# A change to a kernel

A Trainium2 kernel in raw Bass. Each change is traced through the code before it is run; then its result is given, and at the end why.

## The inputs

From the reference program:

~~~python
D_MODEL = 1024
BATCH = 1
SEQ = 256
DEPTH = 2
N_HEADS = 8
HEAD_DIM = 64
N_KV = 2
HPG = N_HEADS // N_KV
ROT_DIM = HEAD_DIM // 4
ROPE_THETA = 500000.0
CMP_LEN = 32
CMP_STRIDE = 16
SLC_LEN = 64
SLC_TOPN = 16
WINDOW = 512
Q_BLOCK = 128
SLC_Q_CHUNK = 64
SCALE = HEAD_DIM ** -0.5
NEG = -1e30
FORCE_INIT = 1e6
FORCE_LOCAL = 2e6
POOL_GROUPS = 4
POOL_WINDOWS = (2, 4, 8, 16)
POOL_WIDTH = 512
POOL_GW = POOL_WIDTH // POOL_GROUPS
ATT_WIDTH = N_HEADS * HEAD_DIM
KV_WIDTH = 3 * 2 * N_KV * HEAD_DIM
GATE_NSA = 3 * N_HEADS
MERGE_GATES = 2 * D_MODEL
IN_WIDTH = ATT_WIDTH + KV_WIDTH + GATE_NSA + POOL_WIDTH + MERGE_GATES
SPLITS = (ATT_WIDTH, ATT_WIDTH + KV_WIDTH, ATT_WIDTH + KV_WIDTH + GATE_NSA,
          ATT_WIDTH + KV_WIDTH + GATE_NSA + POOL_WIDTH)
PEER_HEADS = 8
N_KEYS = 128
N_EXPERTS = N_KEYS * N_KEYS
PEER_TOPK = 16
PEER_DK = 128
PEER_CHUNK = 128
DN_ALPHA = (2 * DEPTH) ** 0.25
DN_BETA = (8 * DEPTH) ** -0.25
LN_EPS = 1e-5
def setup_inputs(seed: int = 0) -> dict:
    key = jax.random.key(seed)
    ks = jax.random.split(key, 20)
    f32 = jnp.float32
    nrm = lambda k, shp, sc: jax.random.normal(k, shp, f32) * sc
    return {
        'x': nrm(ks[0], (BATCH, SEQ, D_MODEL), 1.0),
        'c': nrm(ks[1], (BATCH, D_MODEL), 1.0),
        'w_ada': nrm(ks[2], (DEPTH, D_MODEL, 6 * D_MODEL), D_MODEL ** -0.5),
        'b_ada': nrm(ks[3], (DEPTH, 6 * D_MODEL), 0.02),
        'w_in': nrm(ks[4], (DEPTH, D_MODEL, IN_WIDTH), D_MODEL ** -0.5),
        'cmp_pe': nrm(ks[5], (DEPTH, 2, CMP_LEN, HEAD_DIM), 0.02),
        'cmp_w1': nrm(ks[6], (DEPTH, 2, CMP_LEN * HEAD_DIM, HEAD_DIM), (CMP_LEN * HEAD_DIM) ** -0.5),
        'cmp_w2': nrm(ks[7], (DEPTH, 2, HEAD_DIM, HEAD_DIM), HEAD_DIM ** -0.5),
        'w_pool': nrm(ks[8], (DEPTH, POOL_GROUPS, POOL_GW, POOL_GW), POOL_GW ** -0.5),
        'pool_scale': 1.0 + nrm(ks[9], (DEPTH, POOL_WIDTH), 0.02),
        'w_lift': nrm(ks[10], (DEPTH, 2, ATT_WIDTH, D_MODEL), ATT_WIDTH ** -0.5),
        'w_o': nrm(ks[11], (DEPTH, D_MODEL, D_MODEL), D_MODEL ** -0.5 * DN_BETA),
        'ln_g': 1.0 + nrm(ks[12], (DEPTH, 2, D_MODEL), 0.02),
        'ln_b': nrm(ks[13], (DEPTH, 2, D_MODEL), 0.02),
        'peer_wq': nrm(ks[14], (DEPTH, D_MODEL, PEER_HEADS * PEER_DK), D_MODEL ** -0.5),
        'peer_keys': nrm(ks[15], (DEPTH, PEER_HEADS, 2, N_KEYS, PEER_DK // 2), (PEER_DK // 2) ** -0.5),
        'peer_u': nrm(ks[16], (DEPTH, N_EXPERTS, D_MODEL), D_MODEL ** -0.5),
        'peer_v': nrm(ks[17], (DEPTH, N_EXPERTS, D_MODEL), (PEER_HEADS * PEER_TOPK) ** -0.5 * DN_BETA),
    }
def setup_inputs(seed=0):
    import zlib
    import numpy as np
    out = dict(_drawn_inputs(seed))
    spreads = {}
    factors = {'b_ada': 6.347,
     'cmp_pe': 26.477,
     'pool_scale': 8.0,
     'peer_wq': 3.019,
     'peer_keys': 3.016,
     'peer_u': 3.426,
     'peer_v': 3.04}
    for name, (base, spread) in spreads.items():
        noise = np.random.default_rng([zlib.crc32(name.encode()), seed]).standard_normal(out[name].shape)
        drawn = base * np.exp(spread * noise) if base else spread * noise
        out[name] = jnp.asarray(drawn.astype(out[name].dtype))
    for name, factor in factors.items():
        out[name] = (out[name] * factor).astype(out[name].dtype)
    return out
~~~

## The kernel

This version passes the check below. Parts that the changes do not touch are left out, as marked.

~~~python
import concourse.bass as bass
from concourse import mybir
import numpy as np
F32 = mybir.dt.float32
F32R = mybir.dt.float32r
BF16 = mybir.dt.bfloat16
U32 = mybir.dt.uint32
ACT = mybir.ActivationFunctionType
ALU = mybir.AluOpType
AX = mybir.AxisListType.X
P = 128
D = 1024
T = 256
L = 2
KT = D // P
TT = T // P
HEADS, HD, GROUPS = 8, 64, 2
# ... lines 18 to 21 left out
ROT = HD // 4
POOL_G = 4
POOL_W = (2, 4, 8, 16)
PAD = 16
PH, NK, TOPK = 8, 128, 16
SCALE = HD ** -0.5
# ... lines 28 to 30 left out
RING = 4
ADA = 6 * KT
ADA_PRE = 2 * KT
ADA_LATE = ADA - ADA_PRE
LATE_RING = 3
N_PRE = L * ADA_PRE
S_PROJ = 31
S_LIFT = S_PROJ
S_OUT = S_LIFT + KT
S_QUERY = S_OUT + KT
S_KEYS = S_QUERY + PH
# ... lines 42 to 50 stand in the diff
M_CMASK = M_CROPE + 2 * CP
M_ANY = M_CMASK + TT * CP
M_VSEL = M_ANY + TT
# ... lines 54 to 62 left out
    def __init__(self, nc, name, per_layer, before=0):
        self.sem = nc.alloc_semaphore(name)
        self.per_layer, self.before = per_layer, before
    def at(self, layer, n):
        return layer * self.per_layer + (n + self.before)
def program(nc, stream, late, ln_cols, x_in, c_in, b_ada, pack, ln_gb, const_keep, const_mix, const_bf, out):
# ... lines 69 to 75 left out
    w_hi = keep("w_hi", [RING, D], F32R)
    w_lo = keep("w_lo", [RING, D], F32R)
# ... lines 78 to 81 left out
    kc = keep("kc", [KEEP])
# ... lines 83 to 106 left out
    def mix(name, shape, dtype=F32, at=None):
        n = int(np.prod(shape))
        a = off[0] if at is None else at
        if at is None:
            off[0] += (n + 7) // 8 * 8
        assert a + n <= NK * T, (name, a + n)
        return nc.alloc_sbuf_tensor_at(name, [P] + shape, dtype, offset=big_at + 4 * a), a
    act0_hi, _ = mix("act0_hi", [KT, T], F32R)
    act0_lo, _ = mix("act0_lo", [KT, T], F32R)
    hf, hf_at = mix("hf", [KT, T])
    z_ln, _ = mix("z_ln", [TT, D], at=hf_at)
    opf, _ = mix("opf", [POOL_G, T], at=hf_at)
    mf, _ = mix("mf", [2, T], at=hf_at + POOL_G * T)
    wp, wp_at = mix("wp", [PACK])
    cm, _ = mix("cm", [MIX])
    qk_raw, qk_raw_at = mix("qk_raw", [8, T])
    prod, _ = mix("prod", [2, 2, T], at=qk_raw_at)
    qk, _ = mix("qk", [6, T])
    zpe, zpe_at = mix("zpe", [2, 2, T])
    prob_t, _ = mix("prob_t", [2, 2 * T], at=zpe_at)
    vtok, _ = mix("vtok", [2, T])
    gate3, _ = mix("gate3", [TT, 24])
    pin, _ = mix("pin", [POOL_G, PAD + T])
    psum2, _ = mix("psum2", [2, PAD + T])
    pooled, _ = mix("pooled", [POOL_G, T])
    gab, gab_at = mix("gab", [KT, 2, T])
    hid_k, _ = mix("hid_k", [CP])
    hid_v, _ = mix("hid_v", [HEADS, CP])
    hid_t, _ = mix("hid_t", [2, P], at=hf_at)
    kc_raw, _ = mix("kc_raw", [CP])
    kc_t1, _ = mix("kc_t1", [CP])
    kc_rot, _ = mix("kc_rot", [CP])
    vc_sel, _ = mix("vc_sel", [HPG, P])
    pc, _ = mix("pc", [TT, HEADS, CP])
    pc_m, _ = mix("pc_m", [TT, HEADS])
    pc_t, _ = mix("pc_t", [TT, P])
    prob, _ = mix("prob", [2, 2 * T])
    nmax, _ = mix("nmax", [2 * HEADS, 2])
    rsum, _ = mix("rsum", [2 * HEADS, 2])
    rope_t, _ = mix("rope_t", [2, T])
    g_row, _ = mix("g_row", [D], at=qk_raw_at)
    diag, _ = mix("diag", [KT, P], at=qk_raw_at + D)
    ln_row, _ = mix("ln_row", [2, D], at=gab_at)
    LN_END = (gab_at + 2 * D + T - 1) // T
# ... lines 151 to 157 stand in the diff
    ci, _ = mix("ci", [2 * PH, TOPK], U32, at=r_at + 256)
    ij, _ = mix("ij", [2 * PH, 2, TOPK], U32, at=r_at + 512)
    half_v, _ = mix("half_v", [2, TOPK], at=r_at + 1024)
    work, _ = mix("work", [2, NK], at=r_at + 1056)
    cand, _ = mix("cand", [TOPK, TOPK], at=r_at + 1312)
    cand2, _ = mix("cand2", [TOPK, TOPK], at=r_at + 1568)
    ab, _ = mix("ab", [2, TOPK], U32, at=r_at + 1824)
    onehot, _ = mix("onehot", [2, TOPK, TOPK], at=r_at + 1856)
    rsm, _ = mix("rsm", [2 * PH], at=r_at + 2368)
    work_s, _ = mix("work_s", [2, NK], at=r_at + 2384)
    sv_s, _ = mix("sv_s", [TOPK], at=r_at + 2640)
    ci_s, _ = mix("ci_s", [TOPK], U32, at=r_at + 2656)
    ij_s, _ = mix("ij_s", [2, TOPK], U32, at=r_at + 2672)
    ij_f, _ = mix("ij_f", [2, TOPK], at=r_at + 2704)
    c_tmp, _ = mix("c_tmp", [D], at=0)
    bf_stage, _ = mix("bf_stage", [2 * P], at=D)
    assert top[0] <= big_at and big_at + 4 * NK * T <= nc.sbuf_usable_end, (big_at, nc.sbuf_usable_end)
    ps = nc.alloc_psum_tensor("ps", [P, 8, 512], F32)
    ident, perm = kc[:, K_IDENT:K_IDENT + P], kc[:, K_PERM:K_PERM + P]
    iota, ones = kc[:, K_IOTA:K_IOTA + P], kc[:, K_ONES:K_ONES + P]
    zeros = kc[:, K_PERM + ROT:K_PERM + ROT + PAD]
# ... lines 179 to 190 left out
    def sig(name, per_layer, before=0):
        return Signal(nc, name, per_layer, before)
    raw_loaded = [sig(f"raw_loaded{r}", 16 * SLOTS // RING, 16 * N_PRE // RING) for r in range(RING)]
    lo_ready = [sig(f"lo_ready{r}", SLOTS // RING, N_PRE // RING + 1) for r in range(RING)]
# ... lines 195 to 197 left out
    hi_ready = sig("hi_ready", SLOTS)
    slot_used = sig("slot_used", SLOTS, RING)
# ... lines 200 to 209 left out
    proj_out = sig("proj_out", S_PROJ)
# ... lines 211 to 247 left out
    var_ready = sig("var_ready", 4)
    std_ready = sig("std_ready", 4)
    shift_ready = sig("shift_ready", 4)
# ... lines 251 to 256 stand in the diff
    sel_shift = sig("sel_shift", 1)
    sel_exp = sig("sel_exp", 1)
    routed = sig("routed", 1)
# ... lines 260 to 265 left out
    gates_applied = sig("gates_applied", T // 4)
    g_hi_out = sig("g_hi_out", NK // 4)
    g_ready = sig("g_ready", NK // 4, 1)
# ... lines 269 to 274 stand in the diff
            sp.dma_start(c_silu[:], c_in.to_broadcast([P, D])).then_inc(start_loaded.sem, 16)
            sp.dma_start(kc[:], const_keep).then_inc(start_loaded.sem, 16)
            sp.dma_start(bf_stage[:], const_bf).then_inc(start_loaded.sem, 16)
# ... lines 278 to 280 left out
            with sp.Fori(0, (N_PRE + L * SLOTS) // RING + 1) as j:
                for r in range(RING):
                    sp.wait_ge(lo_ready[r].sem, j + 1)
# ... lines 284 to 288 left out
        def _(pool):
            def lo(l, j):
                r = RING - 1
                pool.wait_ge(hi_ready.sem, hi_ready.at(l, RING * j + RING))
                pool.tensor_tensor(w_lo[:, r, :], raw[:, r, :], w_hi[:, r, :].bitcast(F32), ALU.subtract).then_inc(lo_ready[r].sem, 1)
            def load_late(l, i):
                r = i % LATE_RING
                if i >= LATE_RING:
                    pool.wait_ge(late_used.sem, late_used.at(l, i - LATE_RING + 1))
                pool.nop()
                pool.dma_start(late_sb[:, r, :], late[l, i]).then_inc(late_loaded[r].sem, 16)
            def pooling(l, g):
                pool.wait_ge(proj_out.sem, proj_out.at(l, 12 + g))
# ... lines 302 to 312 left out
            def load_rows(l, which):
                for k in range(2):
                    pool.dma_start(ln_row[:, k, :], ln_gb[l, 2 * which + k].to_broadcast([P, D])).then_inc(ln_loaded.sem, 16)
            def finish(l, which):
# ... lines 317 to 321 left out
                for t in range(TT):
# ... lines 323 to 325 left out
            lo(0, 0)
            with pool.Fori(0, L) as l:
                pool.wait_ge(g_ready.sem, g_ready.at(l, 0))
                pool.tensor_tensor(pin[:, :, 0:PAD], zeros.unsqueeze(1).to_broadcast([P, POOL_G, PAD]),
                                   zeros.unsqueeze(1).to_broadcast([P, POOL_G, PAD]), ALU.mult)
# ... lines 331 to 333 left out
                for s in range(S_UP):
                    if s and s % RING == 0:
                        lo(l, s // RING)
                    if s == LATE_AT - 1:
# ... lines 338 to 345 stand in the diff
                        pooling(l, (13, 14, 15, 17).index(s))
                    if s == S_LIFT + KT + 1:
# ... lines 348 to 358 stand in the diff
                                       sel[:, 1, bass.ds(4 * k, 4)].unsqueeze(2).to_broadcast([P, 4, P]),
                                       ALU.subtract).then_inc(oh2_diff.sem, 1)
                for b in range(4):
                    distance(b, b)
                with pool.Fori(1, T // 16) as i:
# ... lines 364 to 367 left out
                lo(l, S_DOWN // RING)
                pool.dma_start(c_silu[:], c_in.to_broadcast([P, D])).then_inc(c_loaded.sem, 16)
                half = (LN_END + 3) // 4
                with pool.Fori(1, half) as i:
                    lo(l, i + S_DOWN // RING)
                pool.wait_ge(g_ready.sem, g_ready.at(l, half))
# ... lines 374 to 379 left out
        def _(act):
            def hi(l, j, i):
                r = i % RING
                act.wait_ge(raw_loaded[r].sem, raw_loaded[r].at(l, 16 * (j + i // RING + 1)))
                act.wait_ge(slot_used.sem, l * SLOTS + RING * j + (i + 1))
                act.activation(w_hi[:, r, :], raw[:, r, :], ACT.Copy).then_inc(hi_ready.sem, 1)
            def product(l, j, i):
                act.wait_ge(slot_used.sem, slot_used.at(l, RING * j + (i + 1)))
# ... lines 388 to 397 left out
            def norm(l, which, gate_bank):
                act.wait_ge(gate_spread.sem, gate_spread.at(l, which + 1))
                act.copy(g_row[:, 0:512], ps[:, gate_bank, :])
                act.copy(g_row[:, 512:1024], ps[:, gate_bank + 1, :]).then_inc(gate_row.sem, 1)
# ... lines 402 to 408 left out
            def attend(l, n):
# ... lines 410 to 418 left out
                if 1 <= n <= 16:
# ... lines 420 to 424 left out
                    act.copy(prob_t[:, u % 2, 0:w], ps[:, 4 + u % 2, 0:w]).then_inc(pt_out.sem, 1)
                if n in (10, 17):
                    t = n // 16
                    act.wait_ge(pv_done.sem, pv_done.at(l, HEADS * (t + 1)))
                    act.activation(act1_hi[:, 0:HPG, t * P:(t + 1) * P], ps[:, 6 + t, :].rearrange("p (c t) -> p c t", c=HPG),
                                   ACT.Copy).then_inc(o_hi.sem, 1)
# ... lines 431 to 434 left out
            with act.Fori(0, L) as l:
                build_h(l, 0, 2)
                for s in range(S_PROJ):
                    if s:
                        hi(l, 0, s + AHEAD)
                    product(l, 0, s)
                    bank = ps[:, s % 2, 0:T]
# ... lines 442 to 448 stand in the diff
                        if s == 11:
                            act.wait_ge(pads_zero.sem, pads_zero.at(l, 1))
                        a = act.copy(pin[:, s - 11, PAD:], bank)
                    else:
                        if s == 15:
                            act.wait_ge(x_ready.sem, x_ready.at(l, 0))
                        a = act.activation(gab[:, (s - 15) % KT, (s - 15) // KT, :], bank, ACT.Tanh, scale=0.5)
                    a.then_inc(proj_out.sem, 1)
# ... lines 457 to 463 left out
                    if s == 15:
                        act.wait_ge(cmp_turned.sem, cmp_turned.at(l, 1))
                        act.copy(pc_t[:], ps[:, 7, 0:TT * P].rearrange("p (a c) -> p a c", a=TT)).then_inc(cmp_pt.sem, 1)
# ... lines 467 to 470 left out
                for n in range(2):
                    act.wait_ge(pool_mixed.sem, pool_mixed.at(l, n + 1))
                    for g in (2 * n, 2 * n + 1):
                        act.activation(opf[:, g, :], ps[:, 2 + n, (g % 2) * T:(g % 2 + 1) * T], ACT.Copy, scale=pool_sc[:, g:g + 1])
                    act.drain()
                    act.activation(act1_hi[:, 4 + 2 * n:6 + 2 * n, :], opf[:, 2 * n:2 * n + 2, :], ACT.Copy).then_inc(pool_hi.sem, 1)
                for k in range(KT):
                    s = S_LIFT + k
                    hi(l, 0, s + AHEAD)
                    act.wait_ge(merged.sem, merged.at(l, k + 1))
                    act.activation(act0_hi[:, k, :], mf[:, k % 2, :], ACT.Copy).then_inc(merged_hi.sem, 1)
                norm(l, 0, 6)
                for k in range(KT):
                    hi(l, 0, S_OUT + k + AHEAD)
                norm_end(l, 0)
                build_h(l, 1, 2)
                for k in range(PH):
# ... lines 488 to 493 stand in the diff
                    if k < PH - 1:
# ... lines 495 to 502 stand in the diff
                        product(l, i + S_UP // RING, n)
                        act.nop()
# ... lines 505 to 520 stand in the diff
                    act.drain()
                    act.activation(oh2[:, b], oh2[:, b], ACT.Relu, scale=-1.0, bias=1.0).then_inc(oh2_ready.sem, 1)
                with act.Fori(0, T // 16) as i:
# ... lines 524 to 526 left out
                def gated(i, b):
                    act.activation(g_hi[:, b].rearrange("p a t -> p (a t)"),
                                   experts[:, bass.ds(RING * i, RING), :].rearrange("p a t -> p (a t)"), ACT.Copy).then_inc(g_hi_out.sem, 1)
                def down(i, b, more=True):
                    hi(l, i + S_DOWN // RING, AHEAD)
                    if more:
                        gated(i + 1, b)
                    for n in range(1, RING):
                        hi(l, i + S_DOWN // RING, n + AHEAD)
# ... lines 536 to 549 left out
        def _(dve):
            def lo(l, j, i):
                r = i % RING
                if r == RING - 1:
                    return
                dve.wait_ge(hi_ready.sem, hi_ready.at(l, RING * j + (i + 1)))
                dve.tensor_tensor(w_lo[:, r, :], raw[:, r, :], w_hi[:, r, :].bitcast(F32), ALU.subtract).then_inc(lo_ready[r].sem, 1)
# ... lines 557 to 563 left out
            def fold_norm(l, which):
# ... lines 565 to 569 left out
                dve.tensor_tensor(sc, sc, gain, ALU.mult).then_inc(mods_ready.sem, 1)
# ... lines 571 to 575 left out
            def norm(l, which, bank, last_slot):
                dve.wait_ge(gate_row.sem, gate_row.at(l, which + 1))
                dve.wait_ge(x_ready.sem, x_ready.at(l, which))
                dve.wait_ge(slot_used.sem, slot_used.at(l, last_slot + 1))
# ... lines 580 to 593 left out
                def shift(t):
# ... lines 595 to 604 left out
                    dve.scalar_tensor_tensor(nbias[:, t:t + 1], mean, -1.0, r, ALU.mult, ALU.mult).then_inc(shift_ready.sem, 1)
# ... lines 606 to 651 left out
            def late_row(l, i):
                r = i % LATE_RING
                row = late_sb[:, r, :]
                dve.wait_ge(late_loaded[r].sem, late_loaded[r].at(l, 16 * (i // LATE_RING + 1)))
                dve.tensor_tensor_reduce(row, row, c_silu[:], 1.0, 0.0, ALU.mult, ALU.add,
                                         acc_late[:, i:i + 1]).then_inc(late_used.sem, 1)
# ... lines 658 to 662 left out
            dve.drain().then_inc(lo_ready[0].sem, 1)
            dve.drain().then_inc(lo_ready[1].sem, 1)
            dve.drain().then_inc(lo_ready[2].sem, 1)
            dve.drain().then_inc(lo_ready[3].sem, 1)
# ... lines 667 to 669 left out
            dve.drain().then_inc(normed.sem, TT)
            silu(-1)
            for l in range(L):
                with dve.Fori(0, ADA_PRE // RING) as j:
                    for r in range(RING):
                        dve.wait_ge(raw_loaded[r].sem, 16 * j + 16 * (1 + l * ADA_PRE // RING))
                        dve.tensor_tensor_reduce(raw[:, r, :], raw[:, r, :], c_silu[:], 1.0, 0.0, ALU.mult, ALU.add,
                                                 acc4[:, r:r + 1]).then_inc(lo_ready[r].sem, 1)
# ... lines 678 to 684 left out
            for i in range(AHEAD):
                lo(0, 0, i)
            with dve.Fori(0, L) as l:
# ... lines 688 to 690 left out
                build_h(l, 0, act0_hi, act0_lo)
                for s in range(S_PROJ):
                    lo(l, 0, s + AHEAD)
                    if s == 2:
# ... lines 695 to 702 stand in the diff
                        dve.wait_ge(params_loaded.sem, params_loaded.at(l, 16))
                        for a in range(2):
                            dve.wait_ge(proj_out.sem, proj_out.at(l, 7 + a))
                            for h in range(2):
                                d = dve.tensor_tensor(zpe[:, a, h, :].rearrange("p (n c) -> p n c", c=CMP_STRIDE),
                                                      qk_raw[:, 6 + a, :].rearrange("p (n c) -> p n c", c=CMP_STRIDE),
                                                      cmp_pe[:, a, h * CMP_STRIDE:(h + 1) * CMP_STRIDE].unsqueeze(1)
                                                      .to_broadcast([P, T // CMP_STRIDE, CMP_STRIDE]), ALU.add)
                            d.then_inc(zpe_done.sem, 1)
                    if s == 10:
                        dve.wait_ge(cmp_hid_turned.sem, cmp_hid_turned.at(l, 1))
                        dve.tensor_copy(hid_k[:], ps[:, 6, 2 * P:2 * P + CP])
                        dve.tensor_copy(hid_v[:], ps[:, 6, 3 * P:3 * P + CP].unsqueeze(1)
                                        .to_broadcast([P, HEADS, CP])).then_inc(cmp_hid_out.sem, 1)
                    if s == 11:
                        dve.wait_ge(proj_out.sem, proj_out.at(l, 11))
# ... lines 719 to 721 left out
                        dve.tensor_tensor(vc_sel[:], ps[:, 6, P:2 * P].unsqueeze(1).to_broadcast([P, HPG, P]), vsel, ALU.mult).then_inc(cmp_vsel.sem, 1)
# ... lines 723 to 740 left out
                    if s == 15:
# ... lines 742 to 746 left out
                        for t in range(TT):
                            dve.scalar_tensor_tensor(pc_m[:, t, :], pc_m[:, t, :], any_vis[:, t:t + 1],
                                                     gate3[:, t, :].rearrange("p (h b) -> p b h", b=3)[:, 0, :], ALU.mult, ALU.mult)
                        dve.drain()
                        dve.tensor_tensor(pc[:].rearrange("p a h c -> p (a h) c"), pc[:].rearrange("p a h c -> p (a h) c"),
                                          pc_m[:].rearrange("p a h -> p (a h)").unsqueeze(2).to_broadcast([P, TT * HEADS, CP]),
                                          ALU.mult).then_inc(cmp_prob.sem, 1)
# ... lines 754 to 761 left out
                def merge_lo(k):
                    dve.wait_ge(merged_hi.sem, merged_hi.at(l, k + 1))
                    dve.tensor_tensor(act0_lo[:, k, :], mf[:, k % 2, :], act0_hi[:, k, :].bitcast(F32), ALU.subtract).then_inc(merged_ready.sem, 1)
# ... lines 765 to 771 stand in the diff
                    dve.drain()
                    dve.tensor_tensor(mf[:, k % 2, :], prod[:, k % 2, 0, :], prod[:, k % 2, 1, :], ALU.add).then_inc(merged.sem, 1)
                    if k:
# ... lines 775 to 777 left out
                dve.tensor_scalar(mod(2), mod(2), 0.5, None, ALU.mult)
# ... lines 779 to 782 left out
                for k in range(KT):
                    lo(l, 0, S_OUT + k + AHEAD)
                norm(l, 0, 2, S_OUT + KT - 1)
                build_h(l, 1, act1_hi, act1_lo)
                for k in range(PH):
                    lo(l, 0, S_QUERY + k + AHEAD)
# ... lines 789 to 794 stand in the diff
                def best16(vals, idx, src, rest, between):
                    n = len(src)
                    for p in range(n):
# ... lines 798 to 828 left out
                with dve.Fori(16, 24) as i:
                    j = i + S_UP // RING
                    for w in range(2):
# ... lines 832 to 837 left out
                        for h in range(2):
                            dve.tensor_tensor(onehot[:, h], ab[:, h, :].unsqueeze(2).to_broadcast([P, TOPK, TOPK]),
                                              iota[:, 0:TOPK].unsqueeze(1).to_broadcast([P, TOPK, TOPK]), ALU.is_equal)
                        lo(l, j, AHEAD + 2 * w + 1)
                        dve.drain()
                        for h in range(2):
                            dve.tensor_tensor(onehot[:, h], onehot[:, h], ij_f[:, h, :].unsqueeze(1).to_broadcast([P, TOPK, TOPK]), ALU.mult)
                        dve.drain()
                        for h in range(2):
                            dve.tensor_reduce(sel[:, h, bass.ds(TOPK * u, TOPK)], onehot[:, h], AX, ALU.add)
                dve.drain()
# ... lines 849 to 854 stand in the diff
                dve.reciprocal(rsm[:], rsm[:])
# ... lines 856 to 865 stand in the diff
                        d = dve.tensor_scalar(oh1g[:, b, t, :], iota, sel[:, 0, bass.ds(tok, 1)], sel[:, 2, bass.ds(tok, 1)],
                                              ALU.is_equal, ALU.mult)
                    d.then_inc(oh1_ready.sem, 1)
                def apply_gates(k, b):
                    dve.wait_ge(gates_done.sem, gates_done.at(l, k + 1))
                    e = experts[:, :, bass.ds(4 * k, 4)].rearrange("p i t -> p t i")
                    dve.tensor_tensor(e, e, ps[:, 2 + b, :].rearrange("p (t i) -> p t i", t=4), ALU.mult).then_inc(gates_applied.sem, 1)
                for b in range(2):
                    weighted(b, b)
                with dve.Fori(0, T // 8 - 1) as i:
# ... lines 876 to 899 left out
        def _(pe):
            mm = pe.matmul
            def split_ready(l, j, i):
                r = i % RING
                pe.wait_ge(lo_ready[r].sem, lo_ready[r].at(l, j + (i // RING + 1)))
            def turn_x(l, which, banks):
                for t in range(TT):
                    pe.wait_ge(normed.sem, normed.at(l, 2 * which + t - 1))
                    for k in range(KT):
                        m = pe.transpose(ps[:, banks + k // 2, (k % 2) * T + t * P:(k % 2) * T + (t + 1) * P],
                                         x_sb[:, t, k * P:(k + 1) * P], ident)
                        if t == TT - 1 and k % 2:
                            m.then_inc(xt_done.sem, 1)
            def by_features(dst, r, a_hi, a_lo, kts, w_at=0, ready=None):
                n = len(kts)
                for q, k in enumerate(kts):
                    if ready is not None and k % 2 == 0:
                        pe.wait_ge(h_ready.sem, ready + k // 2 + 1)
                    wc = slice((w_at + q) * P, (w_at + q + 1) * P)
                    mm(dst, w_hi[:, r, wc], a_hi[:, k, :], start=(q == 0), stop=False)
# ... lines 920 to 934 stand in the diff
                for k in range(KT):
                    m = mm(ps[:, bank + k // 4, (k % 4) * P:(k % 4 + 1) * P], ones, diag[:, k, :], start=True, stop=True)
                m.then_inc(gate_spread.sem, 1)
            def head(u):
                t, h = u // HEADS, u % HEADS
                return t, h % HPG, h // HPG, (h // HPG) * HD
            def score(l, u):
# ... lines 942 to 945 left out
                for b in range(2):
                    dst = ps[:, 2 + u % 2, b * n:(b + 1) * n]
                    mm(dst, qk[p0:p0 + HD, c, t * P:(t + 1) * P], qk[p0:p0 + HD, 4 + b, 0:n], start=True, stop=False)
                    m = mm(ps[:, 2 + u % 2, b * n + t * P:(b + 1) * n], ident_bf, mask_bf, start=False, stop=True)
# ... lines 950 to 958 left out
            def mix_values(l, u):
                t, c, g, p0 = head(u)
                bank = 6 + t
# ... lines 962 to 967 left out
                for b in range(2):
                    for k in range(t + 1):
                        m = mm(ps[p0:p0 + HD, bank, c * P:(c + 1) * P], vtok[:, b, k * P + g * HD:k * P + (g + 1) * HD],
                               prob_t[:, u % 2, (b * (t + 1) + k) * P:(b * (t + 1) + k + 1) * P], start=False,
                               stop=(u % HEADS == HEADS - 1 and b == 1 and k == t), skip_group_check=True)
                m.then_inc(pv_done.sem, 1)
            pe.drain().then_inc(slot_used.sem, RING)
            pe.wait_ge(start_loaded.sem, 96)
            turn_x(0, 0, 2)
            with pe.Fori(0, L) as l:
                for s in range(S_PROJ):
                    if s >= 15:
                        if s == 15:
                            pe.wait_ge(rope_done.sem, rope_done.at(l, 7))
# ... lines 982 to 994 stand in the diff
                        if c:
                            pe.wait_ge(rope_done.sem, rope_done.at(l, c))
                        mm(ps[:, 7, 0:T], perm, qk_raw[:, c, :], start=True, stop=True).then_inc(perm_done.sem, 1)
                    if s == 8:
                        for a in range(2):
                            pe.wait_ge(zpe_done.sem, zpe_done.at(l, a + 1))
                            for n in range(CMP_LEN):
                                src = zpe[:, a, n // CMP_STRIDE, :].rearrange("p (n c) -> p c n", c=CMP_STRIDE)
                                n0 = n // CMP_STRIDE
                                m = mm(ps[0:N_CMP, 6, a * P:(a + 1) * P], src[:, n % CMP_STRIDE, n0:n0 + N_CMP], cmp_w1[:, a, n, :],
# ... lines 1005 to 1011 left out
                    if s == 10:
                        pe.wait_ge(cmp_hid_out.sem, cmp_hid_out.at(l, 1))
                        mm(ps[:, 6, 2 * CP:3 * CP], cmp_w2[:, 0, :], hid_k[:], start=True, stop=True)
                        mm(ps[:, 6, P:2 * P], hid_v[:].rearrange("p h c -> p (h c)"), cmp_w2[:, 1, :], start=True, stop=True).then_inc(cmp_kv.sem, 1)
                    if s == 11:
                        pe.wait_ge(cmp_kraw.sem, cmp_kraw.at(l, 1))
                        pe.wait_ge(rope_done.sem, rope_done.at(l, 6))
                        mm(ps[:, 7, 0:CP], perm, kc_raw[:], start=True, stop=True).then_inc(perm_done.sem, 1)
# ... lines 1020 to 1047 left out
                for k in range(KT):
                    s = S_LIFT + k
                    split_ready(l, 0, s)
                    if k < 2:
                        pe.wait_ge(proj_out.sem, proj_out.at(l, S_PROJ))
# ... lines 1053 to 1055 left out
                    by_features(ps[:, k % 2, T:2 * T], s % RING, act1_hi, act1_lo, range(4, 8), w_at=4).then_inc(slot_used.sem, 1)
                spread_gate(l, 0, 6)
                for k in range(KT):
# ... lines 1059 to 1061 left out
                    for t in range(TT):
                        tc = slice(t * P, (t + 1) * P)
                        for h in range(2):
                            wc = slice(512 * h, 512 * h + 512)
                            dst = ps[:, 2 + 2 * t + h, :]
                            mm(dst, act0_hi[:, k, tc], w_hi[:, s % RING, wc], start=(k == 0), stop=False)
                            mm(dst, act0_hi[:, k, tc], w_lo[:, s % RING, wc], start=False, stop=False)
                            m = mm(dst, act0_lo[:, k, tc], w_hi[:, s % RING, wc], start=False, stop=(k == KT - 1))
                    m.then_inc(slot_used.sem, 1)
                turn_x(l, 1, 2)
                for k in range(PH):
                    s = S_QUERY + k
                    split_ready(l, 0, s)
                    if k >= 2:
# ... lines 1076 to 1096 stand in the diff
                        split_ready(l, i + S_UP // RING, n)
                        if not (first and n < 2):
# ... lines 1099 to 1105 stand in the diff
                    for t in range(TT):
# ... lines 1107 to 1112 stand in the diff
                    if first:
                        pe.wait_ge(sel_out.sem, sel_out.at(l, 1))
                    else:
                        pe.wait_ge(gates_applied.sem, gates_applied.at(l, k - 1))
                    for t in range(4):
                        m = mm(ps[:, 2 + b % 2, t * P:(t + 1) * P], oh2[:, b, t, :], oh1g[:, b % 2, t, :], start=True, stop=True)
# ... lines 1119 to 1121 left out
                with pe.Fori(1, T // 16) as i:
                    for b in range(4):
                        gates(4 * i + b, b, False)
                def down(i, b, first=False, last=False):
                    pe.wait_ge(g_ready.sem, g_ready.at(l, i + 1))
                    for n in range(RING):
                        split_ready(l, i + S_DOWN // RING, n)
                        for t in range(TT):
                            tc = slice(t * P, (t + 1) * P)
                            for h in range(2):
                                wc = slice(512 * h, 512 * h + 512)
                                dst = ps[:, 4 + 2 * t + h, :]
# ... lines 1134 to 1136 left out
                        m.then_inc(slot_used.sem, 1)
# ... lines 1138 to 1144 left out
def _tables():
# ... lines 1146 to 1148 left out
    half = ROT // 2
# ... lines 1150 to 1165 left out
    mix = np.zeros((P, MIX), f)
# ... lines 1167 to 1232 left out
    before = np.zeros((P, 2 * L, 2, KT), np.float32)
# ... lines 1234 to 1244 left out
    stream, late, before, bias, pack, ln_gb = _layout(*weights)
    keep, mix, bf = _tables()
# ... lines 1247 to 1254 left out
~~~

## The check

Each version is built for the chip and then run in the instruction-level simulator with its race detector on. The run must end, and the outputs must be finite and agree with the reference within bounds. A version can fail by a data race, a semaphore race, a deadlock, NaN or inf, wrong values, a read of memory that it has not written, or a refusal by the build. The simulator fills memory that was never written with NaN and refuses most reads of bytes that still belong to an earlier tile.

## Change 1, to the kernel above

~~~diff
--- before.py
+++ after.py
@@ -42,9 +42,11 @@
 S_UP = S_KEYS + 1
 S_DOWN = S_UP + NK
 SLOTS = S_DOWN + NK
+ROUTE_ROW = 116
 AHEAD = 3
 LATE_AT = 10
-LATE_STEPS = list(range(LATE_AT, LATE_AT + 2 * KT)) + list(range(S_LIFT, S_OUT)) + list(range(S_QUERY, S_KEYS))
+LATE_STEPS = sorted(list(range(LATE_AT, S_PROJ)) + [10, 12, 13]) + list(range(S_QUERY, S_KEYS))
+assert len(LATE_STEPS) == ADA_LATE
 K_IDENT, K_PERM, K_IOTA, K_ONES, KEEP = 0, P, 2 * P, 3 * P, 4 * P
 M_ROPE = 0
 M_CROPE = M_ROPE + 4 * T
@@ -151,7 +153,9 @@
     late_sb, _ = mix("late_sb", [LATE_RING, D], at=wp_at)
     q_hi, _ = mix("q_hi", [PH, T], F32R, at=64 * T)
     q_lo, _ = mix("q_lo", [PH, T], F32R, at=72 * T)
-    r_at = 96 * T
+    kb_hi, _ = mix("kb_hi", [PH, 2 * NK], F32R, at=80 * T)
+    kb_lo, _ = mix("kb_lo", [PH, 2 * NK], F32R, at=88 * T)
+    r_at = (ROUTE_ROW - 2 * PH * 2 * NK // T) * T
     scores, _ = mix("scores", [2 * PH, 2, NK], at=r_at)
     r_at += 2 * PH * 2 * NK
     sv, _ = mix("sv", [2 * PH, TOPK], at=r_at)
@@ -251,6 +255,9 @@
     normed = sig("normed", 4, 2)
     q_hi_out = sig("q_hi_out", PH)
     q_ready = sig("q_ready", PH)
+    kb_zero = sig("kb_zero", 1)
+    kb_hi_out = sig("kb_hi_out", 1)
+    kb_lo_out = sig("kb_lo_out", 1)
     keys_scored = sig("keys_scored", PH - 1)
     scores_out = sig("scores_out", PH)
     gelu_done = sig("gelu_done", NK)
@@ -269,6 +276,8 @@
     stored = sig("stored", 0)
     def mod(j):
         return mods_l[:, j * KT:(j + 1) * KT]
+    def late_rows(s):
+        return [i for i, at in enumerate(LATE_STEPS) if at == s]
     with nc.Block() as block:
         @block.sync
         def _(sp):
@@ -338,8 +347,9 @@
                         pool.wait_ge(cmp_hid.sem, cmp_hid.at(l, 1))
                         for i in range(LATE_RING):
                             load_late(l, i)
-                    if s in LATE_STEPS and LATE_STEPS.index(s) + LATE_RING < ADA_LATE:
-                        load_late(l, LATE_STEPS.index(s) + LATE_RING)
+                    for i in late_rows(s):
+                        if i + LATE_RING < ADA_LATE:
+                            load_late(l, i + LATE_RING)
                     if s == 13:
                         pool.wait_ge(tables_loaded.sem, tables_loaded.at(l, 16))
                     if s in (13, 14, 15, 17):
@@ -348,11 +358,19 @@
                         pool.wait_ge(merged_ready.sem, merged_ready.at(l, KT))
                         pool.nop()
                         load_rows(l, 0)
+                    if s in (S_OUT + 2, S_OUT + 3, S_OUT + 4, S_OUT + 6):
+                        n = (S_OUT + 2, S_OUT + 3, S_OUT + 4, S_OUT + 6).index(s)
+                        z = zeros[:, 0:1].to_broadcast([P, PH * NK])
+                        dst = (kb_hi if n < 2 else kb_lo)[:, (n % 2) * PH // 2:(n % 2 + 1) * PH // 2, :]
+                        p = pool.tensor_tensor(dst.rearrange("p h k -> p (h k)"), z, z, ALU.mult)
+                        if n == 3:
+                            p.then_inc(kb_zero.sem, 1)
                     if s == S_QUERY + 1:
                         finish(l, 0)
                 with pool.Fori(0, NK // RING) as i:
                     lo(l, i + S_UP // RING)
                 pool.wait_ge(sel_out.sem, sel_out.at(l, 1))
+                pool.wait_ge(slot_used.sem, slot_used.at(l, S_DOWN))
                 pool.nop()
                 def distance(k, b):
                     pool.tensor_tensor(oh2[:, b], iota.unsqueeze(1).to_broadcast([P, 4, P]),
@@ -442,7 +460,8 @@
                     if s < 8:
                         a = act.copy(qk_raw[:, s, :], bank)
                     elif s < 10:
-                        a = act.copy(vtok[:, s - 8, :], bank)
+                        a = act.copy(vtok[:, s - 8, :].rearrange("p (t c) -> p t c", t=TT),
+                                     ps[:, 0, :].rearrange("p (t b c) -> p t b c", t=TT, b=2)[:, :, s - 8, :])
                     elif s == 10:
                         a = act.activation(gate3[:], bank.rearrange("p (a c) -> p a c", a=TT)[:, :, 0:24], ACT.Tanh, scale=0.5)
                     elif s < 15:
@@ -488,6 +507,14 @@
                     hi(l, 0, S_QUERY + k + AHEAD)
                     product(l, 0, S_QUERY + k)
                     act.activation(q_hi[:, k, :], ps[:, (S_QUERY + k) % 2, 0:T], ACT.Copy).then_inc(q_hi_out.sem, 1)
+                    if k == PH - 2:
+                        act.drain()
+                        act.wait_ge(kb_zero.sem, kb_zero.at(l, 1))
+                        for p in range(2):
+                            pp = slice(p * HD, (p + 1) * HD)
+                            a = act.activation(kb_hi[pp, :, p * NK:(p + 1) * NK],
+                                               w_hi[pp, S_KEYS % RING, :].bitcast(F32).rearrange("p (h k) -> p h k", h=PH), ACT.Copy)
+                        a.then_inc(kb_hi_out.sem, 1)
                 hi(l, 0, S_KEYS + AHEAD)
                 act.wait_ge(x_ready.sem, x_ready.at(l, 1))
                 for k in range(PH):
@@ -495,8 +522,8 @@
                         act.wait_ge(keys_scored.sem, keys_scored.at(l, k + 1))
                     else:
                         product(l, 0, S_KEYS)
-                    act.copy(scores[:, 2 * k:2 * k + 2].rearrange("p u h k -> p h u k"),
-                             ps[:, 2 + 2 * (k % 2):4 + 2 * (k % 2), 0:2 * NK].rearrange("p h (u k) -> p h u k", u=2)).then_inc(scores_out.sem, 1)
+                    act.copy(scores[:, 2 * k:2 * k + 2].rearrange("p u h k -> p (u h k)"),
+                             ps[:, 2 + k % 4, :]).then_inc(scores_out.sem, 1)
                 def up(i):
                     for n in range(RING):
                         hi(l, i + S_UP // RING, n + AHEAD)
@@ -505,16 +532,20 @@
                         act.activation(experts[:, RING * i + n, :], ps[:, n % 2, 0:T], ACT.Gelu_apprx_tanh).then_inc(gelu_done.sem, 1)
                 with act.Fori(0, 16) as i:
                     up(i)
-                with act.Fori(16, 24) as i:
+                with act.Fori(16, 25) as i:
                     up(i)
                 act.wait_ge(sel_shift.sem, sel_shift.at(l, 1))
                 act.activation(sv[:], sv[:], ACT.Exp).then_inc(sel_exp.sem, 1)
+                with act.Fori(25, ROUTE_ROW // RING) as i:
+                    up(i)
                 act.wait_ge(routed.sem, routed.at(l, 1))
-                with act.Fori(24, 32) as i:
+                with act.Fori(ROUTE_ROW // RING, NK // RING - 1) as i:
                     up(i)
                 act.wait_ge(sel_turned.sem, sel_turned.at(l, 1))
                 act.copy(sel[:, 0:2, :].rearrange("p a t -> p (a t)"), ps[:, 2, :])
                 act.copy(sel[:, 2, :], ps[:, 3, 0:T]).then_inc(sel_out.sem, 1)
+                with act.Fori(NK // RING - 1, NK // RING) as i:
+                    up(i)
                 def one_hot(k, b):
                     act.wait_ge(oh2_diff.sem, oh2_diff.at(l, k + 1))
                     act.activation(oh2[:, b], oh2[:, b], ACT.Abs)
@@ -695,8 +726,8 @@
                         dve.wait_ge(tables_loaded.sem, tables_loaded.at(l, 16))
                     if s == 2:
                         dve.memset(hid_t[:], 0.0)
-                    if LATE_AT <= s < LATE_AT + 2 * KT:
-                        late_row(l, s - LATE_AT)
+                    for i in late_rows(s):
+                        late_row(l, i)
                     if 2 <= s <= 7:
                         rotate(l, s - 2)
                     if s == 8:
@@ -765,7 +796,6 @@
                 for k in range(KT):
                     s = S_LIFT + k
                     lo(l, 0, s + AHEAD)
-                    late_row(l, 2 * KT + k)
                     dve.wait_ge(slot_used.sem, slot_used.at(l, s + 1))
                     dve.scalar_tensor_tensor(prod[:, k % 2], gab[:, k], 1.0, ps[:, k % 2, :].rearrange("p (a t) -> p a t", a=2),
                                              ALU.add, ALU.mult).then_inc(lift_read.sem, 1)
@@ -789,6 +819,14 @@
                     late_row(l, 3 * KT + k)
                     dve.wait_ge(q_hi_out.sem, q_hi_out.at(l, k + 1))
                     dve.tensor_tensor(q_lo[:, k, :], ps[:, (S_QUERY + k) % 2, 0:T], q_hi[:, k, :].bitcast(F32), ALU.subtract).then_inc(q_ready.sem, 1)
+                    if k == PH - 2:
+                        dve.wait_ge(kb_zero.sem, kb_zero.at(l, 1))
+                        dve.wait_ge(lo_ready[S_KEYS % RING].sem, lo_ready[S_KEYS % RING].at(l, S_KEYS // RING + 1))
+                        for p in range(2):
+                            pp = slice(p * HD, (p + 1) * HD)
+                            d = dve.tensor_copy(kb_lo[pp, :, p * NK:(p + 1) * NK],
+                                                w_lo[pp, S_KEYS % RING, :].bitcast(F32).rearrange("p (h k) -> p h k", h=PH))
+                        d.then_inc(kb_lo_out.sem, 1)
                 add_bias(5, 6)
                 dve.wait_ge(scores_out.sem, scores_out.at(l, PH))
                 lo(l, 0, S_KEYS + AHEAD)
@@ -849,6 +887,9 @@
                 dve.tensor_copy(rsm[:], sv[:, :, 0])
                 dve.drain()
                 dve.tensor_tensor(sv[:], sv[:], rsm[:].unsqueeze(2).to_broadcast([P, 2 * PH, TOPK]), ALU.subtract).then_inc(sel_shift.sem, 1)
+                with dve.Fori(24, 26) as i:
+                    for n in range(RING):
+                        lo(l, i + S_UP // RING, n + AHEAD)
                 dve.wait_ge(sel_exp.sem, sel_exp.at(l, 1))
                 dve.tensor_reduce(rsm[:], sv[:], AX, ALU.add)
                 dve.drain()
@@ -856,10 +897,11 @@
                 dve.drain()
                 dve.tensor_tensor(sel[:, 2, :].rearrange("p (u k) -> p u k", k=TOPK), sv[:],
                                   rsm[:].unsqueeze(2).to_broadcast([P, 2 * PH, TOPK]), ALU.mult).then_inc(routed.sem, 1)
-                with dve.Fori(24, 32) as i:
+                with dve.Fori(26, NK // RING) as i:
                     for n in range(RING):
                         lo(l, i + S_UP // RING, n + AHEAD)
                 dve.wait_ge(sel_out.sem, sel_out.at(l, 1))
+                dve.wait_ge(slot_used.sem, slot_used.at(l, S_DOWN))
                 def weighted(k, b):
                     for t in range(4):
                         tok = 4 * k + t
@@ -920,15 +962,13 @@
                     mm(dst, w_hi[:, r, wc], a_lo[:, k, :], start=False, stop=False)
                     m = mm(dst, w_lo[:, r, wc], a_hi[:, k, :], start=False, stop=(q == n - 1))
                 return m
-            def by_tokens(bank, r):
+            def by_tokens(dst, w):
                 for t in range(TT):
                     tc = slice(t * P, (t + 1) * P)
-                    dst = ps[:, bank, t * P:(t + 1) * P]
                     for k in range(KT):
-                        wc = slice(k * P, (k + 1) * P)
-                        mm(dst, act0_hi[:, k, tc], w_hi[:, r, wc], start=(k == 0), stop=False)
-                        mm(dst, act0_hi[:, k, tc], w_lo[:, r, wc], start=False, stop=False)
-                        m = mm(dst, act0_lo[:, k, tc], w_hi[:, r, wc], start=False, stop=(k == KT - 1))
+                        mm(dst(t), act0_hi[:, k, tc], w(w_hi, k), start=(k == 0), stop=False)
+                        mm(dst(t), act0_hi[:, k, tc], w(w_lo, k), start=False, stop=False)
+                        m = mm(dst(t), act0_lo[:, k, tc], w(w_hi, k), start=False, stop=(k == KT - 1))
                 return m
             def spread_gate(l, which, bank):
                 pe.wait_ge(diag_ready.sem, diag_ready.at(l, which + 1))
@@ -982,13 +1022,20 @@
                         score(l, s - 15)
                     split_ready(l, 0, s)
                     if s >= 2:
-                        pe.wait_ge(proj_out.sem, proj_out.at(l, s - 1))
-                    if 8 <= s <= 10:
-                        m = by_tokens(s % 2, s % RING)
-                    else:
+                        pe.wait_ge(proj_out.sem, proj_out.at(l, s if s == 10 else s - 1))
+                    if s == 8:
+                        split_ready(l, 0, 9)
+                        v = 8 % RING
+                        m = by_tokens(lambda t: ps[:, 0, t * 2 * P:(t + 1) * 2 * P].rearrange("p (b c) -> p b c", b=2),
+                                      lambda w, k: w[:, v:v + 2, k * P:(k + 1) * P])
+                    elif s == 10:
+                        m = by_tokens(lambda t: ps[:, 0, t * P:t * P + 3 * HEADS],
+                                      lambda w, k: w[:, 10 % RING, k * P:k * P + 3 * HEADS])
+                    elif s != 9:
                         m = by_features(ps[:, s % 2, 0:T], s % RING, act0_hi, act0_lo, range(KT),
                                         ready=h_ready.at(l, 0) if s == 0 else None)
-                    m.then_inc(slot_used.sem, 1)
+                    if s != 9:
+                        m.then_inc(slot_used.sem, 2 if s == 8 else 1)
                     if 1 <= s <= 6:
                         c = s - 1
                         pe.wait_ge(proj_out.sem, proj_out.at(l, c + 1))
@@ -1076,21 +1123,19 @@
                         pe.wait_ge(q_ready.sem, q_ready.at(l, k - 1))
                     by_features(ps[:, s % 2, 0:T], s % RING, act1_hi, act1_lo, range(KT),
                                 ready=h_ready.at(l, 4) if k == 0 else None).then_inc(slot_used.sem, 1)
-                split_ready(l, 0, S_KEYS)
                 pe.wait_ge(q_ready.sem, q_ready.at(l, PH))
-                r = S_KEYS % RING
+                pe.wait_ge(kb_hi_out.sem, kb_hi_out.at(l, 1))
+                pe.wait_ge(kb_lo_out.sem, kb_lo_out.at(l, 1))
                 for k in range(PH):
-                    if k >= 2:
-                        pe.wait_ge(scores_out.sem, scores_out.at(l, k - 1))
+                    if k >= 4:
+                        pe.wait_ge(scores_out.sem, scores_out.at(l, k - 3))
                     for v in range(2):
                         t, h = (2 * k + v) // PH, (2 * k + v) % PH
-                        tc, wc = slice(t * P, (t + 1) * P), slice(h * P, (h + 1) * P)
-                        for p in range(2):
-                            pp = slice(p * HD, (p + 1) * HD)
-                            dst = ps[:, 2 + 2 * (k % 2) + p, v * NK:(v + 1) * NK]
-                            mm(dst, q_hi[pp, h, tc], w_hi[pp, r, wc], start=True, stop=False)
-                            mm(dst, q_hi[pp, h, tc], w_lo[pp, r, wc], start=False, stop=False)
-                            m = mm(dst, q_lo[pp, h, tc], w_hi[pp, r, wc], start=False, stop=True)
+                        tc = slice(t * P, (t + 1) * P)
+                        dst = ps[:, 2 + k % 4, v * 2 * NK:(v + 1) * 2 * NK]
+                        mm(dst, q_hi[:, h, tc], kb_hi[:, h, :], start=True, stop=False)
+                        mm(dst, q_hi[:, h, tc], kb_lo[:, h, :], start=False, stop=False)
+                        m = mm(dst, q_lo[:, h, tc], kb_hi[:, h, :], start=False, stop=True)
                     m.then_inc(keys_scored.sem if k < PH - 1 else slot_used.sem, 1)
                 def up(i, first):
                     for n in range(RING):
@@ -1099,7 +1144,7 @@
                             pe.wait_ge(gelu_done.sem, gelu_done.at(l, RING * i + (n - 1)))
                         by_features(ps[:, n % 2, 0:T], n, act1_hi, act1_lo, range(KT)).then_inc(slot_used.sem, 1)
                 up(0, True)
-                with pe.Fori(1, NK // RING) as i:
+                with pe.Fori(1, NK // RING - 1) as i:
                     up(i, False)
                 pe.wait_ge(routed.sem, routed.at(l, 1))
                 for a in range(3):
@@ -1107,6 +1152,8 @@
                         at = a * T + t * P
                         m = pe.transpose(ps[:, 2 + at // 512, at % 512:at % 512 + P], sel[:, a, t * P:(t + 1) * P], ident)
                 m.then_inc(sel_turned.sem, 1)
+                with pe.Fori(NK // RING - 1, NK // RING) as i:
+                    up(i, False)
                 def gates(k, b, first):
                     pe.wait_ge(oh2_ready.sem, oh2_ready.at(l, k + 1))
                     pe.wait_ge(oh1_ready.sem, oh1_ready.at(l, k + 1))
~~~

### Trace

1. The diff, hunk by hunk.
 - Constants: `ROUTE_ROW = 116`, and a new `LATE_STEPS`.
 - Buffers: `kb_hi` at 80T and `kb_lo` at 88T. `scores` and the routing buffers move.
 - Signals: `kb_zero`, `kb_hi_out`, `kb_lo_out`. Helper: `late_rows`.
 - Pool: several late loads per step, four zero writes of kb, and a wait on `slot_used` at S_DOWN.
 - ACT: vtok comes from bank 0, `kb_hi` copy, flat scores copy, and up loops split at 25, 29 and 31.
 - DVE: late rows by table, `kb_lo` copy, lo loops split at 26, and a wait at S_DOWN.
 - PE: slots 8 and 9 multiplied together, 24-column gates, keys in banks 2..5, and the sel transposes before the last up.

2. Late table. S_PROJ=31, S_OUT=39, S_QUERY=47, S_KEYS=55, S_UP=56, S_DOWN=184. range(10,31) gives 21, plus 3, plus 8, which is 32 = ADA_LATE. The rows are 0,1 at s=10; 2 at 11; 3,4 at 12; 5,6 at 13; 7 at 14; up to 23 at 30. Query rows 24+k match `late_row(l, 3 * KT + k)`.
 - Pool at s=10 loads 3 and 4 after rows 0 and 1 are used. At s=11 it loads 5, at s=12 it loads 6 and 7, at s=13 it loads 8 and 9. Row 6 (DVE s=13) comes from Pool s=12.
 - Pool at s waits for DVE at s. That DVE step needs hi of slot s+3, hence slot s-1 used, and the Pool share of that slot was issued at an earlier step. No cycle.
 - Rows 24..26 now load at s=28..30 and wait in `late_sb`. That range already held late rows through lift and output.

3. Space. kb_hi is 8*256 = 2048 elements = 8T, so it fills 80T..88T, and kb_lo fills 88T..96T. Scores are 4096 = 16T at 100T..116T. Routing ends at 116*256+2704+32 = 32432, below 32768.

4. Does zeroing kb hit live data? The zeros run at s=41,42,43,45, after `merged_ready.at(l, KT)` at s=40, so projection, attention, pooling and lift are over. The danger is `ln_row` at gab_at, loaded at s=40 before kb_lo is zeroed.
 - PACK and MIX are left out. The visible pieces (cmp_w1 8192, cmp_w2 256, pool weights 512, pe 64; rope 1024, masks, vsel 512) give a gab_at of about 24600, plus a pooling table that `tables_loaded` at s=13 suggests. 96T is 24576. The sum leans to no overlap, but the exact figure is not printed.

5. Are the zeros legal and complete? z is [P,1] broadcast to 1024. `(n % 2) * PH // 2` gives 0:4 and 4:8, so each dst is 4*256 = 1024. The four ops cover both buffers. Each Q7 core takes its instructions in order, so the increment on n=3 covers all four.

6. kb_hi. At k=6 ACT reads w_hi slot 55 (r=3). Its hi was issued at k=5 (47+5+3), followed by `act.drain()`. The h k view of 1024 columns lands in columns p*128 of each head on partitions p*64, over the zeros. `kb_zero` orders it after Pool.

7. kb_lo. Slot 55 low is Pool's `lo(l, 13)`, issued at s=52. DVE waits for `lo_ready[3].at(l, 14)`, the same count split_ready used. Pool reaches s=52 once DVE row 28 (k=4) is done, which is before k=6, so no deadlock. Reuse of w slot r=3 needs slot_used of 55, which PE gives after waiting on both kb signals. The removed `split_ready(l, 0, S_KEYS)` is thereby covered, since PE no longer reads w there.

8. Key scores. The block-diagonal product sums over 128 partitions, with zeros in the other half, giving column p*128+key. Bank 2+k%4 holds v, p, key, and the copy to `(u h k)` keeps that order.
 - k=4 writes bank 2 after scores_out 1; k=7 writes bank 5 after scores_out 4. No bank is shared with ACT at one time.
 - The v=1 start clears the bank's bits, but group v=0 is already finished, and by the PSUM page of the Trainium skill its data stay.
 - Banks 2..5 held the transposed x, which `h_ready` before the queries closes.

9. Slots 8 and 9. PE at s=8 waits for proj_out 7 (ACT step 6 has left bank 0) and both splits; lo 9 is at DVE s=6. Moving [P,2,128] is 256 columns; t=0,1 fill the 512 columns. ACT s=8 and s=9 read b=0 and b=1 into t,c order, which mix_values indexes as k*P+g*HD. `slot_used` rises by 2, so hi 12 and 13 are released. PE s=10 rewrites bank 0 after proj_out 10, meaning ACT step 9. s=11 uses bank 1, read at ACT step 7. s=12 waits for 11. Gates write 24 columns and ACT reads exactly 24.

10. Up phase overlays. ACT i=0..24 fills rows 0..99: q and kb are dead once PE has passed the keys, and row 99 ends before scores. i=25..28 fills rows 100..115 after `sel_shift`, when scores have been consumed. i=29,30 fills rows 116..123 after `routed`, when sv and rsm are done.

11. Deadlock in the split loops. up(24) uses slots 152..155; DVE i=23 gave lo through 154. DVE then does i=24 (156..158, whose hi came in up(24)), and i=25 (160..162, whose hi is in up(25)). up(25) needs 156..158, and the sel_shift wait before it is already met. up(26) needs 160..162. up(27) needs DVE i=26, after `routed`, which waits on sel_exp, issued before up(25). It closes.

12. Tail. PE after up(30) transposes sel to banks 2 and 3 and then does up(31). ACT after up(30) waits for sel_turned, copies, then up(31). PE slot 180 needs hi 180, issued in up(30). The banks differ from 0 and 1. Pool and DVE wait for `slot_used` 184 before oh2 and oh1g, so any act1 overlay is safe.

13. Does the earlier `sel_out` leave experts rows 126 and 127 unordered for DVE? slot_used covers PE, not the last two Gelus. But apply_gates waits for `gates_done`, PE gates wait for `oh2_ready`, and ACT raises that after up(31) with a drain between. Ordered.

14. Weighing. No certain fault was found. The least visible point is the gap between kb_lo's end at 96T and `ln_row`. The riskiest new access is DVE's read of the last experts rows after the early sel_out, closed by `pe.wait_ge(oh2_ready.sem, oh2_ready.at(l, k + 1))`. The forecast is a pass.

Verdict before the run: it passes the check (chance of passing: 86 in 100).

### Result

The version passed the check.

## Why change 1 passed

A near version failed with a data race:

~~~text
RaceCondition: Serialization hazard (Pool instruction with Q7 core 4 reading SBUF partitions 64-79 then Pool instruction with Q7 core 0 reading SBUF partitions 64-79): the earlier instruction is Pool instruction #65 and engine Pool is only synchronized with Pool instructions through #64 when the current instruction issues; two Q7 cores both reading, or both writing, the same 16 SBUF partitions at the same time can corrupt data and hang the Pool engine (seen on trn2 hardware). Make the Pool engine wait for the earlier instruction's completion before it issues the current one.
Earlier instruction:
[cut]
~~~

From that version to this one:

~~~diff
--- before.py
+++ after.py
@@ -361,7 +361,7 @@
                     if s in (S_OUT + 2, S_OUT + 3, S_OUT + 4, S_OUT + 6):
                         n = (S_OUT + 2, S_OUT + 3, S_OUT + 4, S_OUT + 6).index(s)
-                        half, pp = n % 2, slice((n % 2) * HD, (n % 2 + 1) * HD)
-                        z = kc[pp, K_PERM + ROT:K_PERM + ROT + 1].unsqueeze(1).to_broadcast([HD, PH, NK])
-                        p = pool.tensor_tensor((kb_hi if n < 2 else kb_lo)[pp, :, (1 - half) * NK:(2 - half) * NK], z, z, ALU.mult)
+                        z = zeros[:, 0:1].to_broadcast([P, PH * NK])
+                        dst = (kb_hi if n < 2 else kb_lo)[:, (n % 2) * PH // 2:(n % 2 + 1) * PH // 2, :]
+                        p = pool.tensor_tensor(dst.rearrange("p h k -> p (h k)"), z, z, ALU.mult)
                         if n == 3:
                             p.then_inc(kb_zero.sem, 1)
@@ -510,4 +510,5 @@
                     if k == PH - 2:
                         act.drain()
+                        act.wait_ge(kb_zero.sem, kb_zero.at(l, 1))
                         for p in range(2):
                             pp = slice(p * HD, (p + 1) * HD)
@@ -820,4 +821,5 @@
                     dve.tensor_tensor(q_lo[:, k, :], ps[:, (S_QUERY + k) % 2, 0:T], q_hi[:, k, :].bitcast(F32), ALU.subtract).then_inc(q_ready.sem, 1)
                     if k == PH - 2:
+                        dve.wait_ge(kb_zero.sem, kb_zero.at(l, 1))
                         dve.wait_ge(lo_ready[S_KEYS % RING].sem, lo_ready[S_KEYS % RING].at(l, S_KEYS // RING + 1))
                         for p in range(2):
@@ -1123,5 +1125,4 @@
                                 ready=h_ready.at(l, 4) if k == 0 else None).then_inc(slot_used.sem, 1)
                 pe.wait_ge(q_ready.sem, q_ready.at(l, PH))
-                pe.wait_ge(kb_zero.sem, kb_zero.at(l, 1))
                 pe.wait_ge(kb_hi_out.sem, kb_hi_out.at(l, 1))
                 pe.wait_ge(kb_lo_out.sem, kb_lo_out.at(l, 1))
~~~

The place that could most easily have broken is the Pool zeroing of `kb_hi` and `kb_lo`, because of which partitions its operands start on. In this version `z = zeros[:, 0:1].to_broadcast([P, PH * NK])` and `dst` both cover all 128 partitions. Every Pool compute instruction printed then gives each Q7 core the same 16 partitions, and no two cores meet on one group.

The near version zeroed only the unused half: `pp = slice((n % 2) * HD, (n % 2 + 1) * HD)`, with `z = kc[pp, ...]`. For odd n the operand starts at partition 64, so core 0 serves partitions 64-79. A full-height Pool instruction serves them with core 4. The message names exactly that pair of cores, both reading 64-79 with no wait between them. Instruction #65 is not printed; likely it is a full-height one such as `lo`, followed by the zeroing at start 64. The rule is the message's.

Full-height zeros bring a second duty: they also cover the halves that ACT and DVE fill. The added `act.wait_ge(kb_zero.sem, kb_zero.at(l, 1))` and `dve.wait_ge(kb_zero.sem, kb_zero.at(l, 1))` put the zeros first. In the near version PE alone waited on `kb_zero`, which was enough only while the zeroed and filled halves were disjoint. Full zeros without these waits: not run.

On a chip. No chip run of this version is shown, and a pass in the simulator leaves that open.

The trace in hindsight. The forecast was right, but the risk shown by the near run was never weighed. Step 5 checked shapes and the order within each core, and did not ask which core serves which partitions across neighbouring Pool instructions. Step 6 did order the `kb_hi` copy after the zeros through `kb_zero`; step 7 does not mention the matching DVE wait, which the code has. Step 12 is loose on "PE slot 180 needs hi 180, issued in up(30)": with `hi(l, i + S_UP // RING, n + AHEAD)`, up(30) issues 179 to 182, so it holds. Step 4 rested on left-out sizes for `gab_at`; the pass settles that doubt for the simulator.

To carry over. When a Pool instruction is added on a slice of partitions, compare its start partition with those of all Pool instructions before and after it that no wait or explicit drain of Pool separates from it, since cores are counted from the operand's start. When zeroing is widened to full height, check that every writer of the filled part waits for it.
